# A change to a kernel

A Trainium2 kernel in raw Bass. Each change is traced through the code before it is run; then its result is given, and at the end why.

## The inputs

From the reference program:

~~~python
D_MODEL = 1024
BATCH = 1
SEQ = 256
DEPTH = 2
CHUNK = 64
HEAD_DIM = 64
SWA_HEADS = 8
SWA_KV_HEADS = 2
SWA_GROUP = SWA_HEADS // SWA_KV_HEADS
SWA_WINDOW = 128
SWA_WIN_CHUNKS = (SWA_WINDOW + CHUNK - 1) // CHUNK
RWKV_HEADS = 4
RWKV_W_RANK = 64
RWKV_A_RANK = 64
RWKV_G_RANK = 128
RWKV_GN_EPS = 64e-5
FOX_HEADS = 4
FOX_BLOCK = 128
DSA_HEADS = 4
IDX_HEADS = 4
IDX_DIM = 64
DSA_TOPK_MAX = 256
DSA_BLOCK = 128
D_FF = 2816
N_EXPERTS = 8
TOP_K = 2
D_FF_EXPERT = 1408
N_DENSE = (DEPTH + 1) // 2
N_MOE = DEPTH // 2
N_BRANCHES = 4
DN_ALPHA = (2 * DEPTH) ** 0.25
DN_BETA = (8 * DEPTH) ** -0.25
LN_EPS = 1e-5
ATTN_SCALE = HEAD_DIM ** -0.5
IDX_SCALE = IDX_DIM ** -0.5
IDX_W_SCALE = IDX_HEADS ** -0.5
SWA_Q = SWA_HEADS * HEAD_DIM
SWA_KV = SWA_KV_HEADS * HEAD_DIM
RWKV_W = RWKV_HEADS * HEAD_DIM
FOX_W = FOX_HEADS * HEAD_DIM
DSA_W = DSA_HEADS * HEAD_DIM
MIX_WIDTHS = (SWA_Q, RWKV_W, FOX_W, DSA_W)
MIX_WIDTH = SWA_Q + RWKV_W + FOX_W + DSA_W
D_IN = sum(IN_GROUPS)
def setup_inputs(seed=0):
    out = dict(first_inputs(seed))
    for name, value in second_inputs(seed + 1).items():
        if name != "x":
            out[name + "_2"] = value
    return out
def setup_inputs(seed=0):
    import zlib
    import numpy as np
    out = dict(_drawn_inputs(seed))
    spreads = {}
    factors = {'swa_sinks': 8.0,
     'rwkv_w_up': 7.309,
     'rwkv_a0': 6.648,
     'rwkv_k_k': 7.495,
     'rwkv_k_a': 3.299,
     'rwkv_gn_g': 4.112,
     'rwkv_gn_b': 6.802,
     'gate_bias': 3.128,
     'router_b': 3.87,
     'norm_mem_q_2': 8.0,
     'norm_mem_kv_2': 8.0,
     'ev_q_gain_2': 8.0,
     'ev_k_gain_2': 8.0,
     'ev_b_s_2': 4.086,
     'ev_ln_g_2': 5.612,
     'ev_ln_b_2': 8.0,
     'od_b_g_2': 8.0,
     'od_o_gain_2': 3.782,
     'xa_q_gain_2': 8.0,
     'xa_k_gain_2': 8.0}
    for name, (base, spread) in spreads.items():
        noise = np.random.default_rng([zlib.crc32(name.encode()), seed]).standard_normal(out[name].shape)
        drawn = base * np.exp(spread * noise) if base else spread * noise
        out[name] = jnp.asarray(drawn.astype(out[name].dtype))
    for name, factor in factors.items():
        out[name] = (out[name] * factor).astype(out[name].dtype)
    return out
~~~

## The kernel

This version passes the check below. Parts that the changes do not touch are left out, as marked.

~~~python
import numpy as np
import concourse.bass as bass
from concourse import mybir
from contextlib import ExitStack
P = 128
S = 256
NT = S // P
D = 1024
KT = D // P
HD = 64
DEPTH = 2
CH = 64
NCH = S // CH
DFF = 2816
FT = DFF // P
NEXP = 8
# ... lines 17 to 32 left out
NCOLS = 0
# ... lines 34 to 90 left out
def cols_units(n, jobs=1):
# ... lines 92 to 99 stand in the diff
GLA_COLS = [4, 5, 6, 7, 0, 1, 2, 3, 8, 9, 10, 11]
KMIX_COLS = [(512, 128), (2820, 64), (3204, 64)]
TOK_COLS = [(640, 128), (2304, 260), (2884, 64), (3268, 4)]
assert sum(n for _, n in TOK_COLS) == TM_COLS
# ... lines 104 to 108 left out
N_GATES = 16
# ... lines 110 to 113 left out
FFN_UNITS = [("up", 256, 1)] * FT + [("down", 2, 1)] * (FT // 2)
# ... lines 115 to 120 left out
DENSE = 3
# ... lines 122 to 124 left out
NBLK = NEXP - DENSE
# ... lines 126 to 132 stand in the diff
for _name, _units in STAGES:
    U0[_name] = len(PLACES)
    PLACES += _units
STAGE_END = {name: U0[name] + len(units) for name, units in STAGES}
def used_value(u):
    return sum(x[2] for x in PLACES[:u + 1] if x)
# ... lines 139 to 146 left out
def split_value(u):
    return sum(1 for x in PLACES[:u + 1] if x)
def following(u):
    return next((g for g in range(u + 1, len(PLACES)) if PLACES[g]), None)
def before(u, at):
    return next((g for g in range(u - 1, -1, -1) if at[g] == at[u]), None)
JOB0 = {name: used_value(U0[name] - 1) if U0[name] else 0 for name, _ in STAGES}
def attention_units():
    out = {}
    n = 0
    for stage, kinds in (("mix0", (("swa", 4), ("fox", 2), ("dsa", 2))), ("mix1", (("swa", 4), ("fox", 2), ("dsa", 2))),
                         ("ev", (("moba", 4),)), ("xa0", (("cross0", 4),)), ("xa1", (("cross1", 4),))):
        units = [(kind, h, t) for kind, heads in kinds for h in range(heads) for t in range(NT)]
        out[stage] = (n, units)
        n += len(units)
# ... lines 162 to 168 stand in the diff
for _name, _ in STAGES:
    ACT0[_name] = _n
# ... lines 171 to 186 left out
RAW_GATE = 4
# ... lines 188 to 196 left out
assert _n == PIECES * N_EVV
GLA_FILL = [4, 6, 8, 8, 10]
# ... lines 199 to 205 stand in the diff
MERGE_BANKS = (0, 1, 6, 7)
OT0 = {"mix0": 0, "mix1": 2, "ev": 4, "xa0": 8, "gla": 12, "xa1": 20}
# ... lines 208 to 210 left out
PASSES = ["ffn0", "mix1", "moe", "ln_moe", "ev", "xq0", "ffn1", "gla", "xq1", "ffn2"]
PASS_NO = {name: n for n, name in enumerate(PASSES)}
def pass_value(name, t):
# ... lines 214 to 222 stand in the diff
    fp32, i32 = mybir.dt.float32, mybir.dt.int32
# ... lines 224 to 226 left out
    with ctx:
        def sb(name, shape, dt=fp32):
            return ctx.enter_context(nc.sbuf_tensor(name, shape, dt))
        sems = {}
        def sem(name):
            if name not in sems:
                sems[name] = ctx.enter_context(nc.semaphore(name))
            return sems[name]
# ... lines 235 to 237 left out
        def sb(name, shape, dt=fp32, over=None, skip=0):
            n = int(np.prod(shape[1:]))
            if over is None:
                at[name] = place[0]
                place[0] += 4 * n
            else:
                at[name] = at[over] + 4 * skip
            return nc.alloc_sbuf_tensor_at(name, shape, dt, offset=at[name])
# ... lines 246 to 252 left out
        F = sb("F", [P, F_TILES, S])
# ... lines 254 to 276 left out
              (sb("MT1H", [P, KT, S], f32r, "WK"), sb("MT1L", [P, KT, S], f32r, "WK", 8 * S))]
# ... lines 278 to 283 stand in the diff
        PT = sb("PT", [P, 2, S])
        SELS = sb("SELS", [P, 2, NT, SLOTS], f32r, "SMX")
        SEL = sb("SEL", [P, NT, S])
# ... lines 287 to 293 left out
        TINY = sb("TINY", [P, 256])
# ... lines 295 to 301 left out
        def col(name, n=0):
            return COL[:, _AT[name] + n:_AT[name] + n + 1]
# ... lines 304 to 345 left out
        XN = wk(4096, 2048).rearrange("p (t n) -> p t n", t=NT)
# ... lines 347 to 359 left out
        MEM = OT[:, 0:8, :].rearrange("p (t x) n -> p t (x n)", t=NT)
        KTOK = MEM
# ... lines 362 to 386 left out
        def half(b):
            return bank[b][:, :].rearrange("p (h n) -> p h n", h=2)
# ... lines 389 to 395 left out
        def raw(u):
            n = RAW_AT[u]
            return part(RAW[:, n, :] if n < RING else XRAW[:, n - RING, :], u)
        def wlo(u):
            n = RAW_AT[u]
            return part(WL[:, n, :] if n < RING else XWL[:, n - RING, :], u)
        def whi(u):
            n = HIGH_AT[u]
            return part(WH[:, n, :] if n < HALF else XWH[:, n - HALF, :], u)
# ... lines 405 to 432 left out
        def _(sp):
# ... lines 434 to 444 left out
                sp.dma_start(COL[:, :], a["cols"]).then_inc(sem("params_in"), 16)
                sp.dma_start(SROW[:, :], a["srow"].partition_broadcast(P)).then_inc(sem("params_in"), 16)
                sp.dma_start(CST[:, P:NCONST], a["consts"][:, P:NCONST]).then_inc(sem("params_in"), 16)
            def free(u):
                if before(u, RAW_AT) is not None:
                    sp.wait_ge(sem("gemm_done"), used_value(before(u, RAW_AT)))
# ... lines 451 to 454 left out
            def cols(u, w, c0):
                n = PLACES[u][1]
                for k in (0, KT // 2):
                    put(u, raw(u)[:, k:k + KT // 2, :], tiled(w)[:, k:k + KT // 2, c0:c0 + n])
# ... lines 459 to 516 left out
                        sp.wait_ge(sem("gemm_done"), used_value(u0 + i) + RING * (r - 1))
# ... lines 518 to 534 left out
                        sp.wait_ge(sem("gemm_done"), used_value(U0["keys"] + N_KEYS - 1))
# ... lines 536 to 549 left out
            def simple(stage, parts, w_out, out_rows=(0, 2, 4, 6)):
                u = U0[stage]
                for w, blocks in parts:
                    for i in blocks:
                        free(u)
                        cols(u, w, 256 * i)
                        u += 1
                for r0 in out_rows:
                    free(u)
                    rows(u, tiled(w_out), r0)
                    u += 1
# ... lines 561 to 563 left out
            for j in range(N_KEYS):
                free(U0["keys"] + j)
                cols(U0["keys"] + j, a["xa_w_kv_2"][0], 256 * j)
            sp.wait_ge(sem("merge_taken"), 16 * DEPTH)
# ... lines 568 to 574 stand in the diff
                simple(f"xa{L}", [(a["xa_w_q_2"][L], range(4)), (a["xa_w_kv_2"][L], (6, 7))], a["xa_w_out_2"][L])
# ... lines 576 to 581 left out
        def _(pool):
# ... lines 583 to 596 left out
            for L in range(DEPTH):
# ... lines 598 to 615 left out
                if L == 0:
# ... lines 617 to 620 left out
                    for m in range(DEPTH):
                        pool.wait_ge(sem("mn_high"), m + 1)
                        pool.dma_start(saved[2 * m], MN[m][0][:, :, :]).then_inc(sem("mem_saved"), 16)
                        pool.wait_ge(sem("mn_low"), m + 1)
                        pool.dma_start(saved[2 * m + 1], MN[m][1][:, :, :]).then_inc(sem("mem_saved"), 16)
            pool.wait_ge(sem("mem_saved"), 80)
            pool.wait_ge(sem("merge_taken"), 16 * DEPTH)
            pool.dma_start(MKH[:, :, :], saved[0]).then_inc(sem("mt_back"), 16)
            pool.dma_start(MKL[:, :, :], saved[1]).then_inc(sem("mt_back"), 16)
# ... lines 630 to 633 left out
            pool.dma_start(INV, a["cols"][0:8, at:at + 1].rearrange("p a -> (p a)").partition_broadcast(P), allow_slow_non_contiguous=True)\
# ... lines 635 to 640 stand in the diff
            pool.wait_ge(sem("normed"), pass_value("ln_moe", 1))
            for dst, src in ((ROWS[:, 0:1024], a["ev_b_s_2"][0]), (ROWS[:, 1024:1536], a["ev_ln_g_2"][0]),
# ... lines 643 to 648 left out
            pool.wait_ge(sem("hidden_ready"), OPEN + H0["ffn1"] + FT)
            for w in range(2):
                pool.dma_start(MT[1][w][:, :, :], saved[2 + w]).then_inc(sem("mt_back"), 16)
        @block.tensor
        def _(pe):
# ... lines 654 to 661 left out
            def high_in(u, more=0):
                pe.wait_ge(sem("wh_ready"), split_value(u) + more)
            def low_in(u, more=0):
                pe.wait_ge(sem("wl_ready"), split_value(u) + more)
# ... lines 666 to 681 left out
                    pe.wait_ge(sem("proj_taken"), ACT0[stage] + i - 1)
# ... lines 683 to 697 left out
                last.then_inc(sem("gemm_done"), 1)
            def first_tok(stage, u, norm, src, free=None):
                def high(g, t):
                    for k in range(KT):
                        high_part(norm, t, k)
                        mm(half(g)[:, t, :], XTH[:, k, t * P:(t + 1) * P], whi(u + g)[:, k, :], start=(t == 0 and k == 0), stop=False,
                           skip_group_check=True)
                def low(g, t):
                    for k in range(KT):
                        low_part(norm, t, k)
                        mm(half(g)[:, t, :], XTL[:, k, t * P:(t + 1) * P], whi(u + g)[:, k, :], start=False, stop=False,
                           skip_group_check=True)
                def weight_low(g, t):
                    low_in(u + g)
                    for k in range(KT):
                        last = mm(half(g)[:, t, :], XTH[:, k, t * P:(t + 1) * P], wlo(u + g)[:, k, :], start=False, stop=(k == KT - 1),
                                  skip_group_check=True)
                    return last
                for g in range(2):
                    high_in(u + g)
                    if free is not None:
                        pe.wait_ge(*free)
                    else:
                        bank_free(stage, g)
                    high(g, 0)
                for g in range(2):
                    low(g, 0)
                weight_low(0, 0)
                transposed(norm, src, 1)
                weight_low(1, 0)
                high(0, 1)
                low(0, 1)
                weight_low(0, 1).then_inc(sem("gemm_done"), 1)
                high(1, 1)
                low(1, 1)
                weight_low(1, 1).then_inc(sem("gemm_done"), 1)
# ... lines 734 to 748 left out
                    last.then_inc(sem("gemm_done"), 1)
# ... lines 750 to 776 left out
                    last.then_inc(sem("gemm_done"), 1)
# ... lines 778 to 784 left out
            def tok(stage, u, i, free=None):
                high_in(u)
                if free is not None:
                    pe.wait_ge(*free)
                else:
                    bank_free(stage, i)
                for t in range(NT):
                    dst, tt = half(i % 2)[:, t, :], slice(t * P, (t + 1) * P)
# ... lines 793 to 795 left out
                    low_in(u)
                    for k in range(KT):
# ... lines 798 to 804 stand in the diff
                    if b0 == 0:
                        bank_free(stage, i)
                    for t in range(NT):
                        dst, tt = half(b0 + i % 2)[:, t, :], slice(t * P, (t + 1) * P)
# ... lines 809 to 813 left out
                        for k in range(KT):
                            last = mm(dst, MT[L][0][:, k, tt], wlo(u)[:, k, :], start=False, stop=(k == KT - 1))
                        if t == NT - 1:
# ... lines 817 to 823 stand in the diff
                            last = nc.tensor.transpose(half(K_BANKS[L][h])[:, e, t * P:(t + 1) * P],
                                                       (XN if L else KTOK)[:, t, h * S + e * P:h * S + (e + 1) * P], ident)
# ... lines 826 to 839 left out
                last.then_inc(sem("gemm_done"), 1)
# ... lines 841 to 850 left out
                last.then_inc(sem("gemm_done"), 1)
# ... lines 852 to 859 left out
            def last_pair(u, src, k0s, waits=None, opening=None):
                for t in range(NT):
                    for g in range(2):
# ... lines 863 to 873 left out
                        if t == 1:
                            last.then_inc(sem("gemm_done"), 1)
# ... lines 876 to 882 stand in the diff
                for t in range(NT):
                    for n, x in enumerate((MKH, MKL)):
                        for k in range(KT):
                            mm(dst[:, t, :], x[:, k, t * P:(t + 1) * P], whi(u)[:, k, :], start=(t == 0 and n == 0 and k == 0),
# ... lines 887 to 893 stand in the diff
                        last = mm(dst[:, t, :], MKH[:, k, t * P:(t + 1) * P], wlo(u)[:, k, :], start=False, stop=(k == KT - 1),
                                  skip_group_check=True)
                last.then_inc(sem("gemm_done"), 1)
# ... lines 897 to 903 left out
            def pair_scores(n, unit):
                kind, p, t = unit
                nk, qk, _, _ = pair_at(kind, p, t)
# ... lines 907 to 1037 left out
                                last.then_inc(sem("gemm_done"), 1)
# ... lines 1039 to 1051 left out
                            pe.wait_ge(sem("proj_taken"), ACT0[stage] + N_TAKEN)
# ... lines 1053 to 1186 left out
                pe.wait_ge(sem("proj_taken"), ACT0[stage] + N_TAKEN + N_GATES)
# ... lines 1188 to 1199 left out
                                last.then_inc(sem("gemm_done"), 1)
# ... lines 1201 to 1222 left out
                last.then_inc(sem("gemm_done"), 1)
# ... lines 1224 to 1255 left out
            def moe():
# ... lines 1257 to 1267 left out
                    pe.wait_ge(sem("mt_back"), 32)
# ... lines 1269 to 1312 left out
                    last.then_inc(sem("gemm_done"), 1)
# ... lines 1314 to 1318 left out
                            pe.wait_ge(sem("proj_taken"), ACT0["keys"] + N_KEYS - 1 + n)
# ... lines 1320 to 1336 left out
                        last.then_inc(sem("prep_psum"), 1)
# ... lines 1338 to 1342 left out
                        last.then_inc(sem("prep_psum"), 1)
# ... lines 1344 to 1350 left out
                    last.then_inc(sem("prep_psum"), 1)
# ... lines 1352 to 1375 left out
                    last.then_inc(sem("gemm_done"), 1)
                def down_unit(b, i):
# ... lines 1378 to 1394 left out
                    last.then_inc(sem("gemm_done"), 1)
                def scattered(b):
                    pe.wait_ge(sem("y_high"), b + 1)
                    pe.wait_ge(sem("prep_out"), PREP * (b + 1))
                    if b == 0:
                        pe.wait_ge(sem("expert_y"), DENSE)
                    for x in (YH, YL):
                        if x is YL:
                            pe.wait_ge(sem("expert_y"), DENSE + b + 1)
                        for t in range(NT):
                            for h in range(2):
                                last = mm(bank[2 + 2 * t + h][:, :], SELT[:, b % 2, t * P:(t + 1) * P], x[:, h * 512:(h + 1) * 512],
# ... lines 1407 to 1412 stand in the diff
                    for j in range(2, N_KEYS):
# ... lines 1414 to 1423 left out
                for b in range(NBLK):
                    for n in range(N_EUP):
# ... lines 1426 to 1439 left out
                        if n == 10 and b == 2:
                            pe.wait_ge(sem("prep_out"), PREP * (b + 2))
                            gains()
                    for i in range(N_CHUNKS):
                        down_unit(b, i)
# ... lines 1445 to 1459 stand in the diff
# ... lines 1460 to 1485 left out
                        pe.wait_ge(sem("proj_taken"), ACT0["ev"] + N_EV)
# ... lines 1487 to 1510 left out
                def step(i):
                    if i < 8:
                        if i % 2 == 0:
                            pe.wait_ge(sem("q_ready"), 4 * L + i // 2 + 1)
                        scores(n0 + i, units[i])
                    if i < 4:
                        for _ in range(XA_FILL[i]):
                            next(pieces)
                    if i == 1:
                        queries_turned(3)
                    if 2 <= i < 10:
                        turn(n0 + i - 2, units[i - 2])
                    if i >= 3:
                        if i == 7:
                            pe.wait_ge(sem("proj_taken"), ACT0[stage] + 2)
                        context(n0 + i - 3, units[i - 3])
                for i in range(7):
                    step(i)
                pe.wait_ge(sem("proj_taken"), ACT0[stage] + 2)
# ... lines 1530 to 1568 left out
                pe.wait_ge(sem("proj_taken"), ACT0["gla"] + 4)
# ... lines 1570 to 1613 left out
        def _(act):
            av = nc.scalar.activation
            chain = [0]
            def step(ins):
                chain[0] += 1
                ins.then_inc(sem("act_step"), 1)
                act.wait_ge(sem("act_step"), chain[0])
# ... lines 1621 to 1631 left out
            def split_high(u, loaded=0, jobs=0):
                act.wait_ge(sem(f"slot_loaded{RAW_AT[u]}"), loaded_value(u) + loaded)
                if before(u, HIGH_AT) is not None:
                    act.wait_ge(sem("gemm_done"), used_value(before(u, HIGH_AT)) + jobs)
                av(whi(u), raw(u), ACT.Copy).then_inc(sem("wh_ready"), 1)
# ... lines 1637 to 1640 left out
                av(whi(0)[:, 4:8, :], raw(0)[:, 4:8, :], ACT.Copy).then_inc(sem("wh_ready"), 1)
# ... lines 1642 to 1663 left out
            def memory_high(L):
                act.wait_ge(sem("hidden_ready"), OPEN + H0["ffn0"] + FT)
                for k in range(KT):
                    last = av(MN[L][0][:, k, :], MTN[:, k, :], ACT.Copy, scale=col(f"norm_kv{L}", k))
# ... lines 1668 to 1674 stand in the diff
                for t in range(NT):
# ... lines 1676 to 1678 left out
            def kv_out(stage, n0, L, j, first=0):
                i = n0 + j - first
                act.wait_ge(sem("gemm_done"), JOB0[stage] + i + 1)
                b = half(i % 2)
                if j < 4:
                    act.wait_ge(sem("proj_taken"), ACT0[stage] + i)
                    last = av(XN[:, :, 256 * j:256 * (j + 1)], b, ACT.Copy)
                    for t in range(NT):
                        at = 32 + 4 * t + j
                        last = av(SEL[:, t, :], b[:, t, :], ACT.Square, accum_out=TINY[:, at:at + 1])
                else:
                    last = av(KV_V[L][:, :, 256 * (j - 4):256 * (j - 3)], b, ACT.Copy)
# ... lines 1691 to 1698 stand in the diff
                    for e in range(2):
                        last = av(F[:, 16 + 2 * h + e, :], half(K_BANKS[L][h])[:, e, :], ACT.Copy, scale=col(f"xk_gain{L}", e))
                last.then_inc(sem("k_ready"), 1)
            def proj(stage, i, outs, unread=0):
                act.wait_ge(sem("gemm_done"), JOB0[stage] + i + unread + 1)
                for dst, src, fn, bias in outs:
                    last = av(dst, src, fn) if bias is None else av(dst, src, fn, bias=bias)
                last.then_inc(sem("proj_taken"), 1)
# ... lines 1707 to 1765 left out
                    act.wait_ge(sem("gemm_done"), JOB0[stage] + i + 1)
                    for e in range(2):
                        last = av(UPS[:, i, e, :], half(UP_BANKS[i][e])[:, 1, :], ACT.Copy)
                    last.then_inc(sem("proj_taken"), 1)
# ... lines 1770 to 1895 left out
            def root(name, t):
                centred = name in ("ffn0", "mix1", "moe", "ln_moe")
                if name == "ev":
                    act.wait_ge(sem("normed"), pass_value("ln_moe", t))
                else:
                    act.wait_ge(sem("summed"), NT * SUM_NO[name] + t + 1)
                if centred:
                    sq = av(SQ, X[:, t, :], ACT.Square, bias=TINY[:, 124 + t:125 + t], accum_out=TINY[:, 64 + t:65 + t])
                else:
                    sq = av(SQ if name == "ev" else XN[:, t, :], X[:, t, :], ACT.Square, accum_out=TINY[:, 64 + t:65 + t])
                step(sq)
                av(TINY[:, 66 + t:67 + t], TINY[:, 64 + t:65 + t], ACT.Sqrt, scale=1.0 / D,
                   bias=col("eps_ln" if centred else "eps_rms")).then_inc(sem("root_ready"), 1)
# ... lines 1909 to 1922 left out
                act.wait_ge(sem("gemm_done"), job + 1 + more)
# ... lines 1924 to 1949 left out
            def moe():
# ... lines 1951 to 1953 left out
                        act.wait_ge(sem("prep_psum"), PREP * b + h + 1)
# ... lines 1955 to 1957 left out
                        act.wait_ge(sem("prep_psum"), PREP * b + h + 3)
# ... lines 1959 to 1961 left out
                    act.wait_ge(sem("prep_psum"), PREP * (b + 1))
# ... lines 1963 to 1966 left out
                    act.wait_ge(sem("gemm_done"), used_value(u0 + len(EXP_UNITS) * b + min(2 * c + 1, N_EUP - 1)))
# ... lines 1968 to 1977 left out
                    act.wait_ge(sem("gemm_done"), used_value(u0 + len(EXP_UNITS) * (b + 1) - 1))
                    av(YH[:, :].rearrange("p (h n) -> p h n", h=2), PS[:, 6:8, :], ACT.Copy).then_inc(sem("y_high"), 1)
                av(TINY[:, 78:79], col("eps_rms"), ACT.Sqrt)
                keys = U0["keys"]
# ... lines 1982 to 1992 left out
                key_out(0)
                split_high(keys + 2)
# ... lines 1995 to 2005 stand in the diff
                        act.wait_ge(sem("gemm_done"), job + n + 1)
# ... lines 2007 to 2012 left out
                    for i in range(N_CHUNKS):
# ... lines 2014 to 2023 stand in the diff
                            gathered_high(0)
                for b in range(NBLK):
                    for n in range(len(EXP_UNITS)):
# ... lines 2027 to 2044 left out
                        if n == 13 and b == 2:
# ... lines 2046 to 2048 left out
                            av(COS, COS, ACT.Sin, scale=-1.0, bias=col("half_pi")).then_inc(sem("rope_table"), 1)
                        u = u0 + len(EXP_UNITS) * b + n + 2
                        if u <= STAGE_END["moe"]:
# ... lines 2052 to 2063 stand in the diff
            def ev():
# ... lines 2065 to 2093 left out
                def beside(i):
# ... lines 2095 to 2097 left out
                    if i == 7:
# ... lines 2099 to 2105 stand in the diff
                out_product(u0 + N_EV + N_EVV, 1)
            def xa(L):
# ... lines 2108 to 2111 left out
                def query_roots(i):
                    act.wait_ge(sem("gemm_done"), JOB0[stage] + i + 1)
# ... lines 2114 to 2126 left out
                    act.wait_ge(sem("gemm_done"), JOB0[stage] + 4 + j + 1)
                    av(KV_V[L][:, :, 512 + 256 * j:768 + 256 * j], half(4 + j), ACT.Copy).then_inc(sem("proj_taken"), 1)
# ... lines 2129 to 2154 left out
            def gla():
# ... lines 2156 to 2193 left out
                def out_roots(t):
                    act.wait_ge(sem("go_psum"), 2 * t + 1)
                    for h in range(4):
                        last = av(NQ[:, h * S:(h + 1) * S], half(4 + 2 * t + h // 2)[:, h % 2, :], ACT.Square,
                                  accum_out=TINY[:, 128 + 4 * t + h:129 + 4 * t + h])
                    step(last)
                    av(TINY[:, 136 + 4 * t:140 + 4 * t], TINY[:, 128 + 4 * t:132 + 4 * t], ACT.Sqrt, scale=1.0 / S,
                       bias=col("eps_rms")).then_inc(sem("go_root"), 1)
# ... lines 2202 to 2211 left out
                keys_and_values(range(0, 2))
# ... lines 2213 to 2219 stand in the diff
                out_product(u0 + N_GLA + N_KV, 1)
# ... lines 2221 to 2241 left out
        def _(dve):
# ... lines 2243 to 2245 left out
            def step(ins):
                chain[0] += 1
                ins.then_inc(sem("dve_step"), 1)
                dve.wait_ge(sem("dve_step"), chain[0])
# ... lines 2250 to 2253 left out
            def cols(t, lo, n):
                return t[:, lo:lo + n]
            def stt(out, in0, scalar, in1, op0, op1, **kw):
                return v.scalar_tensor_tensor(out=out, in0=in0, scalar=scalar, in1=in1, op0=op0, op1=op1, **kw)
            def low(u, more=0):
                dve.wait_ge(sem("wh_ready"), split_value(u) + more)
                v.tensor_tensor(wlo(u), raw(u), whi(u).bitcast(fp32), ALU.subtract).then_inc(sem("wl_ready"), 1)
            def xt_low(name, t, gain=None):
                tt = slice(t * P, (t + 1) * P)
                for b in range(2):
                    dve.wait_ge(sem("xth_ready"), 4 * NORM_NO[name] + 2 * t + b + 1)
                    four = slice(4 * b, 4 * b + 4)
                    src = bank[2 + 2 * t + b][:, :].rearrange("p (k n) -> p k n", k=4)
                    if gain is None:
                        last = v.tensor_tensor(XTL[:, four, tt], src, XTH[:, four, tt].bitcast(fp32), ALU.subtract)
                    else:
                        for i in range(4):
                            last = stt(XTL[:, 4 * b + i, tt], src[:, i, :], col(gain, 4 * b + i),
                                       XTH[:, 4 * b + i, tt].bitcast(fp32), ALU.mult, ALU.subtract)
                    last.then_inc(sem("xt_ready"), 1)
# ... lines 2274 to 2286 left out
            def memory_low(L):
                dve.wait_ge(sem("mn_high"), L + 1)
                for k in range(KT):
# ... lines 2290 to 2301 stand in the diff
            def pair_scaled(n, unit):
# ... lines 2303 to 2355 left out
                    dve.wait_ge(sem("proj_taken"), a0 + i + 1)
# ... lines 2357 to 2363 left out
                dve.wait_ge(sem("proj_taken"), a0 + 4)
# ... lines 2365 to 2415 left out
                dve.wait_ge(sem("proj_taken"), a0 + N_TAKEN)
# ... lines 2417 to 2568 left out
                                dve.wait_ge(sem("gemm_done"), used_value(gates + N_GATES - 1) + j + 1)
# ... lines 2570 to 2587 left out
            def product_done(stage, t):
# ... lines 2589 to 2592 left out
                else:
                    dve.wait_ge(sem("gemm_done"), used_value(STAGE_END[stage] - 1))
            def layer_norm(k, stage, name, u):
# ... lines 2596 to 2604 left out
                                           ALU.add, ALU.mult), "summed")
# ... lines 2606 to 2612 stand in the diff
# ... lines 2613 to 2625 left out
            def moe_norm(t):
# ... lines 2627 to 2634 left out
                yield
# ... lines 2636 to 2646 stand in the diff
            def tokens_low(t):
                dve.wait_ge(sem("tokens_high"), t + 1)
                v.tensor_tensor(XKL[:, t, :], X[:, t, :], XKH[:, t, :].bitcast(fp32), ALU.subtract)
            def residual(stage, t, name):
                product_done(stage, t)
                for h in range(2):
                    hc = slice(h * 512, (h + 1) * 512)
# ... lines 2654 to 2660 stand in the diff
                residual(former, 0, "summed")
# ... lines 2662 to 2753 left out
            def moe():
# ... lines 2755 to 2790 left out
                            dve.wait_ge(sem("gemm_done"), used_value(first + len(DENSE_UNITS) * (p + 1) - 1))
# ... lines 2792 to 2803 left out
                def dense(p):
# ... lines 2805 to 2812 left out
                    for i in range(N_CHUNKS):
# ... lines 2814 to 2817 left out
                            step(v.tensor_scalar(X[:, i - 2, :], X[:, i - 2, :], ALPHA, None, ALU.mult))
# ... lines 2819 to 2825 stand in the diff
                            signal(ins, "gains_spread")
# ... lines 2827 to 2829 left out
                def selected(b):
                    if b >= 2:
                        dve.wait_ge(sem("prep_psum"), PREP * (b - 1))
                    signal(v.tensor_tensor(SELS[:, b % 2, :, :], iota.unsqueeze(1).to_broadcast([P, NT, SLOTS]),
                                           VALL[:, :, DENSE + b:DENSE + b + 1].to_broadcast([P, NT, SLOTS]), ALU.is_equal), "sel_ready")
                def gathered_low(b):
                    for h in range(2):
                        dve.wait_ge(sem("prep_out"), PREP * b + h + 3)
                        tokens = slice((b % 2) * P, (b % 2 + 1) * P)
                        v.tensor_tensor(XTL[:, 4 * h:4 * h + 4, tokens], bank[6 + h][:, :].rearrange("p (k n) -> p k n", k=4),
                                        XTH[:, 4 * h:4 * h + 4, tokens].bitcast(fp32), ALU.subtract).then_inc(sem("xg_low"), 1)
# ... lines 2841 to 2849 left out
                def hidden_low(b, c):
                    dve.wait_ge(sem("e_high"), N_CHUNKS * b + c + 1)
                    m = EXP_DOWN[c]
                    v.tensor_tensor(EHL[:, 2 * c:2 * c + m, :], bank[c % 2][:, 0:m * P].rearrange("p (m n) -> p m n", m=m),
                                    EHH[:, 2 * c:2 * c + m, :].bitcast(fp32), ALU.subtract).then_inc(sem("e_low"), 1)
                def y_low(b):
                    dve.wait_ge(sem("y_high"), b + 1)
                    v.tensor_tensor(YL[:, :].rearrange("p (h n) -> p h n", h=2), PS[:, 6:8, :],
                                    YH[:, :].bitcast(fp32).rearrange("p (h n) -> p h n", h=2), ALU.subtract).then_inc(sem("expert_y"), 1)
# ... lines 2859 to 2861 left out
# ... lines 2862 to 2868 stand in the diff
                    dense(p)
                for b in range(NBLK):
# ... lines 2871 to 2887 left out
            def ev():
                u0 = U0["ev"]
                for i in range(4):
                    low(u0 + 2 + i)
                    dve.wait_ge(sem("proj_taken"), ACT0["ev"] + i + 1)
                    sq = NQ[:, (i % 2) * 512:(i % 2 + 1) * 512]
                    x = XN[:, :, 256 * i:256 * (i + 1)]
                    step(v.tensor_tensor(sq.rearrange("p (t n) -> p t n", t=NT), x, x, ALU.mult))
# ... lines 2896 to 2901 stand in the diff
                                            tril.unsqueeze(1).to_broadcast([P, 4, P]), ALU.mult)
# ... lines 2903 to 2933 left out
                dve.wait_ge(sem("proj_taken"), ACT0["ev"] + 6)
# ... lines 2935 to 2968 left out
                        dve.wait_ge(sem("proj_taken"), ACT0["ev"] + 8)
# ... lines 2970 to 3011 left out
            def gla():
# ... lines 3013 to 3053 left out
                        dve.wait_ge(sem("proj_taken"), ACT0["gla"] + 9 + m // 2)
# ... lines 3055 to 3078 left out
                def out_low(t):
                    for n, (lo, hi) in enumerate(PAIRS):
                        tt = slice(t * P, (t + 1) * P)
# ... lines 3082 to 3090 left out
                out_scaled(1)
# ... lines 3092 to 3098 stand in the diff
                for i in range(7, N_KV + 4):
# ... lines 3100 to 3109 left out
            layer_norm(1, "ffn0", "mix1", U0["mix1"])
            mix(1)
# ... lines 3112 to 3124 stand in the diff
            rms_norm("xa0", "ffn1", "norm_ffn0", U0["ffn1"])
            ffn("ffn1")
# ... lines 3127 to 3132 left out
def kernel(**inputs):
# ... lines 3134 to 3136 left out
    def tiles(v):
        return np.asarray(v).reshape(-1, P).T
    cols = np.zeros((P, NCOLS), np.float32)
    def put(name, block):
        cols[:, _AT[name]:_AT[name] + block.shape[1]] = block
    for L in range(DEPTH):
# ... lines 3143 to 3176 left out
~~~

## The check

Each version is built for the chip and then run in the instruction-level simulator with its race detector on. The run must end, and the outputs must be finite and agree with the reference within bounds. A version can fail by a data race, a semaphore race, a deadlock, NaN or inf, wrong values, a read of memory that it has not written, or a refusal by the build. The simulator fills memory that was never written with NaN and refuses most reads of bytes that still belong to an earlier tile.

## Change 1, to the kernel above

~~~diff
--- before.py
+++ after.py
@@ -92,8 +92,8 @@
     return [("cols", 256, jobs)] * n
 OUT_UNITS = [("down", 2, 1)] * 4
 N_EV, N_GLA, N_KV = 10, 12, 6
-N_KEYS = 4
-N_EVV = N_KV - N_KEYS
+N_KEYS = 3
+N_EVV = N_KV - N_KEYS - 1
 XA_UNITS = cols_units(4 + 2) + OUT_UNITS
 EV_COLS = [0, 1, 2, 3, 8, 9, 6, 7, 4, 5]
 EV_ROWS = [4, 6, 0, 2]
@@ -126,7 +126,7 @@
 PREP = 5
 STAGES = [("mix0", MIX_UNITS), ("ffn0", FFN_UNITS), ("mix1", MIX_UNITS), ("keys", cols_units(N_KEYS)),
           ("moe", DENSE_UNITS * DENSE + EXP_UNITS * NBLK),
-          ("ev", cols_units(N_EV + N_EVV) + OUT_UNITS), ("xa0", XA_UNITS), ("ffn1", FFN_UNITS),
+          ("key3", cols_units(1)), ("ev", cols_units(N_EV + N_EVV) + OUT_UNITS), ("xa0", XA_UNITS), ("ffn1", FFN_UNITS),
           ("gla", cols_units(N_GLA + N_KV) + OUT_UNITS), ("xa1", XA_UNITS), ("ffn2", FFN_UNITS)]
 PLACES = []
 U0 = {}
@@ -162,7 +162,7 @@
     return out
 UNITS = attention_units()
 N_TAKEN = N_FEATS + 1
-TAKEN_BY_ACT = {"mix0": N_TAKEN + N_GATES, "ffn0": 0, "mix1": N_TAKEN + N_GATES, "keys": N_KEYS, "moe": 0, "ev": N_EV + N_EVV, "xa0": 2, "ffn1": 0,
+TAKEN_BY_ACT = {"mix0": N_TAKEN + N_GATES, "ffn0": 0, "mix1": N_TAKEN + N_GATES, "keys": N_KEYS, "moe": 0, "key3": 1, "ev": N_EV + N_EVV, "xa0": 2, "ffn1": 0,
                 "gla": N_GLA + N_KV, "xa1": 2, "ffn2": 0}
 ACT0 = {}
 _n = 0
@@ -199,7 +199,7 @@
 assert sum(GLA_FILL) == PIECES * N_KV
 K_BANKS = ((2, 3, 4, 5), (0, 1, 6, 7))
 MEM_BANKS = (0, 1, 6, 7)
-KEY_BANKS = (1, 7)
+KEY_BANKS = (7, 1, 7)
 XA_FILL = [3, 3, 3, 3]
 OPEN = 2
 UP_BANKS = ((0, 1), (6, 7))
@@ -214,9 +214,11 @@
     if name in ("ln_moe", "ev"):
         return NT * PASS_NO["ln_moe"] + 2 * t + 1 + (name == "ev")
     return NT * PASS_NO[name] + t + 1
+def root_value(name, t):
+    return NT * PASS_NO[name] + t + 1
 SUMMED = [name for name in PASSES if name != "ev"]
 SUM_NO = {name: n for n, name in enumerate(SUMMED)}
-NORMED_STAGES = [name for name, _ in STAGES if name != "keys"]
+NORMED_STAGES = [name for name, _ in STAGES if name not in ("keys", "key3")]
 FRONT0 = {name: n + DENSE * (n >= 3) for n, name in enumerate(NORMED_STAGES)}
 AFTER = {name: NORMED_STAGES[n + 1] for n, name in enumerate(NORMED_STAGES[:-1])}
 def program(nc, a, out):
@@ -278,6 +280,7 @@
         MKH, MKL = sb("MKH", [P, KT, S], f32r, "G"), sb("MKL", [P, KT, S], f32r, "G", 24 * S)
         MN = [(sb("MN0H", [P, KT, S], f32r, "WK", 8 * S), sb("MN0L", [P, KT, S], f32r, "WK", 16 * S)),
               (sb("MN1H", [P, KT, S], f32r, "OT"), sb("MN1L", [P, KT, S], f32r, "G"))]
+        ML = [sb("ML0H", [P, KT, S], f32r, "F"), sb("ML0L", [P, KT, S], f32r, "F", 8 * S)]
         MTN = G[:, 0:8, :]
         saved = nc.dram_tensor("memory_halves", [2 * DEPTH, P, KT, S], f32r, kind="Internal").ap()
         SMX = sb("SMX", [P, 4, S])
@@ -568,7 +571,9 @@
             sp.wait_ge(sem("routing"), 2)
             for j in range(NEXP):
                 expert(j, sp.value_load(IDS[0:1, j:j + 1], min_val=0, max_val=NEXP - 1))
-            simple("ev", [(a["ev_w_in_2"][0], EV_COLS), (a["xa_w_kv_2"][0], range(N_KEYS, N_KV))], a["ev_w_out_2"][0], EV_ROWS)
+            free(U0["key3"])
+            cols(U0["key3"], a["xa_w_kv_2"][0], 256 * N_KEYS)
+            simple("ev", [(a["ev_w_in_2"][0], EV_COLS), (a["xa_w_kv_2"][0], range(N_KEYS + 1, N_KV))], a["ev_w_out_2"][0], EV_ROWS)
             for L in range(DEPTH):
                 if L == 1:
                     simple("gla", [(a["od_w_in_2"][0], GLA_COLS), (a["xa_w_kv_2"][1], range(N_KV))], a["od_w_out_2"][0])
@@ -635,6 +640,13 @@
                 .then_inc(sem("pos_loaded"), 16)
             pool.wait_ge(sem("gemm_done"), used_value(U0["moe"] + DENSE * len(DENSE_UNITS) - 1))
             rows("ffn", 1, 1)
+            pool.wait_ge(sem("prep_psum"), PREP * (NBLK - 1) + 2)
+            for w in range(2):
+                pool.dma_start(ML[w][:, :, :], saved[w]).then_inc(sem("mt_back"), 16)
+            first = U0["ev"]
+            pool.wait_ge(sem("wl_ready"), split_value(U0["key3"]))
+            pool.wait_ge(sem("wh_ready"), split_value(first))
+            nc.gpsimd.tensor_tensor(wlo(first), raw(first), whi(first).bitcast(fp32), ALU.subtract).then_inc(sem("wl_ready"), 1)
             pool.wait_ge(sem("gemm_done"), used_value(STAGE_END["moe"] - 1))
             for w in range(2):
                 pool.dma_start(MT[0][w][:, :, :], saved[w]).then_inc(sem("mt_back"), 16)
@@ -798,7 +810,7 @@
                         last = mm(dst, XTH[:, k, tt], wlo(u)[:, k, :], start=False, stop=(k == KT - 1))
                 last.then_inc(sem("gemm_done"), 1)
             def kv_pieces(stage, n0, L, count=N_KV, b0=0):
-                pe.wait_ge(sem("mt_back"), 32 * L + 64)
+                pe.wait_ge(sem("mt_back"), 32 * L + 96)
                 for j in range(count):
                     u, i = U0[stage] + n0 + j, n0 + j
                     high_in(u)
@@ -817,7 +829,7 @@
                             last.then_inc(sem("gemm_done"), 1)
                         yield
             def keys_turned(L):
-                pe.wait_ge(sem("k_scaled"), L + 1)
+                pe.wait_ge(sem("k_scaled"), L + 2)
                 for h in range(4):
                     for e in range(2):
                         for t in range(NT):
@@ -876,7 +888,7 @@
                         elif g == 1:
                             last.then_inc(sem("front_done"), 1)
             def key_high(j):
-                u, dst = U0["keys"] + j, half(KEY_BANKS[j % 2])
+                u, dst = U0["keys"] + j, half(KEY_BANKS[j])
                 high_in(u)
                 if j >= 2:
                     pe.wait_ge(sem("proj_taken"), ACT0["keys"] + j - 1)
@@ -887,7 +899,7 @@
                                stop=False, skip_group_check=True)
                         yield
             def key_low(j):
-                u, dst = U0["keys"] + j, half(KEY_BANKS[j % 2])
+                u, dst = U0["keys"] + j, half(KEY_BANKS[j])
                 low_in(u)
                 for t in range(NT):
                     for k in range(KT):
@@ -1407,6 +1419,22 @@
                                           start=(b == 0 and x is YH), stop=(b == NBLK - 1 and x is YL), skip_group_check=True)
                             if x is YL and b == NBLK - 1:
                                 last.then_inc(sem(("front_done", "moe_out")[t]), 1)
+                def last_key():
+                    u, dst = U0["key3"], half(6)
+                    high_in(u)
+                    pe.wait_ge(sem("mt_back"), 64)
+                    for t in range(NT):
+                        tt = slice(t * P, (t + 1) * P)
+                        for n, x in enumerate(ML):
+                            for k in range(KT):
+                                mm(dst[:, t, :], x[:, k, tt], whi(u)[:, k, :], start=(t == 0 and n == 0 and k == 0), stop=False,
+                                   skip_group_check=True)
+                    low_in(u)
+                    for t in range(NT):
+                        for k in range(KT):
+                            last = mm(dst[:, t, :], ML[0][:, k, t * P:(t + 1) * P], wlo(u)[:, k, :], start=False, stop=(k == KT - 1),
+                                      skip_group_check=True)
+                    last.then_inc(sem("gemm_done"), 1)
                 def keys_ended():
                     for _ in range(2):
                         next(highs[1])
@@ -1445,15 +1473,17 @@
                         if i == 1:
                             hidden_turned(b, N_CHUNKS - 1)
                 scattered(NBLK - 1)
+                last_key()
                 transposed("ev", XN, 0)
             def ev():
                 u0 = U0["ev"]
-                first_tok("ev", u0, "ev", XN)
+                first_tok("ev", u0, "ev", XN, (sem("proj_taken"), ACT0["key3"]))
                 for i in range(1, 6):
                     if i > 1:
                         tok("ev", u0 + i, i)
                     if i == 1:
                         pe.wait_ge(sem("gm_loaded"), 80)
+                        pe.wait_ge(sem("proj_taken"), ACT0["key3"] + 1)
                         for g in range(8):
                             last = nc.tensor.transpose(bank[6 + g // 4][:, (g % 4) * P:(g % 4 + 1) * P], WS[:, g, :], ident)
                         last.then_inc(sem("ev_psum"), 1)
@@ -1668,7 +1698,7 @@
                 last.then_inc(sem("mn_high"), 1)
             def key_out(j):
                 act.wait_ge(sem("gemm_done"), JOB0["keys"] + j + 1)
-                av(KTOK[:, :, 256 * j:256 * (j + 1)], half(KEY_BANKS[j % 2]), ACT.Copy).then_inc(sem("proj_taken"), 1)
+                av(KTOK[:, :, 256 * j:256 * (j + 1)], half(KEY_BANKS[j]), ACT.Copy).then_inc(sem("proj_taken"), 1)
             def key_squares(j):
                 if j == 0:
                     act.wait_ge(sem("proj_taken"), ACT0["keys"] + N_KEYS)
@@ -1691,8 +1721,17 @@
                 last.then_inc(sem("proj_taken"), 1)
                 if j == 3:
                     act.wait_ge(sem("proj_taken"), ACT0[stage] + i + 1)
-            def key_roots(L):
-                av(TINY[:, 40:48], TINY[:, 32:40], ACT.Sqrt, scale=1.0 / 256, bias=col("eps_rms")).then_inc(sem("k_root"), 1)
+            def key_roots(heads):
+                squares, roots = (TINY[:, c:c + 8].rearrange("p (t h) -> p t h", t=NT)[:, :, heads] for c in (32, 40))
+                av(roots, squares, ACT.Sqrt, scale=1.0 / 256, bias=col("eps_rms")).then_inc(sem("k_root"), 1)
+            def last_key_out():
+                act.wait_ge(sem("gemm_done"), JOB0["key3"] + 1)
+                b = half(6)
+                for t in range(NT):
+                    last = av(SEL[:, t, :], b[:, t, :], ACT.Square, accum_out=TINY[:, 35 + 4 * t:36 + 4 * t])
+                step(last)
+                key_roots(slice(N_KEYS, N_KEYS + 1))
+                av(KTOK[:, :, 256 * N_KEYS:256 * (N_KEYS + 1)], b, ACT.Copy).then_inc(sem("proj_taken"), 1)
             def keys_out(L):
                 act.wait_ge(sem("kt_psum"), L + 1)
                 for h in range(4):
@@ -1995,11 +2034,10 @@
                 act.wait_ge(sem("router_top"), 1)
                 av(TINY[:, 70:72], TINY[:, 68:70], ACT.Exp).then_inc(sem("router_out"), 1)
                 key_out(1)
-                split_high(keys + 3)
                 first = U0["moe"]
-                for i in range(2):
-                    key_out(2 + i)
-                    split_high(first + i)
+                split_high(first)
+                key_out(2)
+                split_high(first + 1)
                 for p in range(DENSE):
                     u, h, job = first + len(DENSE_UNITS) * p, H0["moe"] + ET * p, JOB0["moe"] + len(DENSE_UNITS) * p
                     for n in range(ET):
@@ -2014,10 +2052,10 @@
                         split_high(u + ET + i + 2)
                         if p == 0 and i < NT:
                             tokens_high(i)
-                        if p == 0 and i >= NT:
+                        if p == 0 and NT <= i < NT + N_KEYS:
                             key_squares(i - NT)
                         if p == 0 and i == N_CHUNKS - 1:
-                            key_roots(0)
+                            key_roots(slice(0, N_KEYS))
                         if p == DENSE - 1 and i == 1:
                             gathered_out(0)
                         if p == DENSE - 1 and i == 3:
@@ -2052,12 +2090,14 @@
                             split_high(u)
                 y_high(NBLK - 1)
                 av(TINY[:, 78:79], col("eps_rms"), ACT.Sqrt)
-                for name in ("ln_moe", "ev"):
-                    root(name, 0)
+                split_high(U0["ev"])
+                root("ln_moe", 0)
+                root("ln_moe", 1)
+                root("ev", 0)
                 split_high(U0["ev"] + 1)
                 xt_out("ev", 0, "norm_mix0")
-                for name in ("ln_moe", "ev"):
-                    root(name, 1)
+                root("ev", 1)
+                last_key_out()
                 xt_out("ev", 1, "norm_mix0")
             def tok_out(stage, i, c0, fn=ACT.Copy, dst=V2):
                 proj(stage, i, [(dst[:, :, c0:c0 + 256], half(i % 2), fn, None)])
@@ -2099,7 +2139,7 @@
                         ot_high(PAIRS[0:1], n0 + 4, OTWH)
                 def behind(i):
                     for j in EV_DONE[i]:
-                        kv_out("ev", N_EV, 0, N_KEYS + j, N_KEYS)
+                        kv_out("ev", N_EV, 0, N_KEYS + 1 + j, N_KEYS + 1)
                         ahead(u0 + N_EV + j + 1)
                 attention("ev", beside, behind)
                 ot_high(PAIRS[1:2], n0 + n_units, OTWH)
@@ -2213,7 +2253,7 @@
                 out_roots(1)
                 keys_and_values(range(2, 4))
                 out_high(0)
-                key_roots(1)
+                key_roots(slice(0, 4))
                 keys_and_values(range(4, 5))
                 out_high(1)
                 keys_and_values(range(5, N_KV))
@@ -2290,12 +2330,14 @@
                     last = stt(MN[L][1][:, k, :], MTN[:, k, :], col(f"norm_kv{L}", k), MN[L][0][:, k, :].bitcast(fp32),
                                ALU.mult, ALU.subtract)
                 last.then_inc(sem("mn_low"), 1)
-            def keys_scaled(L):
-                dve.wait_ge(sem("k_root"), L + 1)
-                step(v.reciprocal(TINY[:, 48:56], TINY[:, 40:48]))
+            def keys_scaled(n, keys, lo, hi):
+                dve.wait_ge(sem("k_root"), n)
+                roots, scales = (TINY[:, c:c + 8].rearrange("p (t h) -> p t h", t=NT)[:, :, lo:hi] for c in (40, 48))
+                step(v.reciprocal(scales, roots))
                 for t in range(NT):
-                    k4 = (XN if L else KTOK)[:, t, :].rearrange("p (h d) -> p h d", h=4)
-                    ins = v.tensor_tensor(k4, k4, TINY[:, 48 + 4 * t:52 + 4 * t].unsqueeze(2).to_broadcast([P, 4, S]), ALU.mult)
+                    k4 = keys[:, t, lo * S:hi * S].rearrange("p (h d) -> p h d", h=hi - lo)
+                    ins = v.tensor_tensor(k4, k4, TINY[:, 48 + 4 * t + lo:48 + 4 * t + hi].unsqueeze(2).to_broadcast([P, hi - lo, S]),
+                                          ALU.mult)
                 signal(ins, "k_scaled")
             MASK = {"swa": window, "fox": causal, "moba": causal, "dsa": SEL}
             LAYER = [0]
@@ -2606,7 +2648,7 @@
                 def centred(t):
                     step(stt(XN[:, t, :], X[:, t, :], TINY[:, 124 + t:125 + t], ROWS[:, 0:D], ALU.add, ALU.mult))
                 def scaled_up(t):
-                    dve.wait_ge(sem("root_ready"), pass_value(name, t))
+                    dve.wait_ge(sem("root_ready"), root_value(name, t))
                     step(v.reciprocal(TINY[:, 68 + t:69 + t], TINY[:, 66 + t:67 + t]))
                     signal(stt(X[:, t, :], XN[:, t, :], TINY[:, 68 + t:69 + t], ROWS[:, D:2 * D], ALU.mult, ALU.add), "normed")
                 added(0)
@@ -2636,11 +2678,11 @@
                 dve.wait_ge(sem("rows_loaded"), 32 * 2 * DEPTH)
                 step(stt(x, X[:, t, :], TINY[:, 124 + t:125 + t], ROWS[:, 0:D], ALU.add, ALU.mult))
                 yield
-                dve.wait_ge(sem("root_ready"), pass_value("ln_moe", t))
+                dve.wait_ge(sem("root_ready"), root_value("ln_moe", t))
                 step(v.reciprocal(TINY[:, 68 + t:69 + t], TINY[:, 66 + t:67 + t]))
                 signal(stt(X[:, t, :], x, TINY[:, 68 + t:69 + t], ROWS[:, D:2 * D], ALU.mult, ALU.add), "normed")
                 yield
-                dve.wait_ge(sem("root_ready"), pass_value("ev", t))
+                dve.wait_ge(sem("root_ready"), root_value("ev", t))
                 step(v.reciprocal(TINY[:, 68 + t:69 + t], TINY[:, 66 + t:67 + t]))
                 signal(v.tensor_scalar(x, X[:, t, :], TINY[:, 68 + t:69 + t], None, ALU.mult), "normed")
                 yield
@@ -2654,7 +2696,7 @@
                     ins = v.tensor_tensor(X[:, t, hc], bank[2 + 2 * t + h][:, :], X[:, t, hc], ALU.add)
                 signal(ins, name)
             def normed(name, t):
-                dve.wait_ge(sem("root_ready"), pass_value(name, t))
+                dve.wait_ge(sem("root_ready"), root_value(name, t))
                 step(v.reciprocal(TINY[:, 68 + t:69 + t], TINY[:, 66 + t:67 + t]))
                 signal(v.tensor_scalar(XN[:, t, :], X[:, t, :], TINY[:, 68 + t:69 + t], None, ALU.mult), "normed")
             def rms_norm(former, name, gain, u):
@@ -2819,7 +2861,7 @@
                         if p == 1 and i == 2:
                             selected(0)
                         if p == 1 and i == 3:
-                            keys_scaled(0)
+                            keys_scaled(1, KTOK, 0, N_KEYS)
                         if p == DENSE - 1 and i == 0:
                             for w, name in enumerate(("q_gain", "k_gain")):
                                 ins = v.tensor_scalar(SEL[:, 0, HD * w:HD * (w + 1)], ident[:, 0:HD], col(name), None, ALU.mult)
@@ -2862,7 +2904,6 @@
                 low(U0["keys"] + 1)
                 low(U0["keys"] + 2)
                 ordered()
-                low(U0["keys"] + 3)
                 low(first)
                 low(first + 1)
                 for p in range(DENSE):
@@ -2896,6 +2937,8 @@
                     ins = v.tensor_reduce(TINY[:, 128 + 8 * i:136 + 8 * i], sq.rearrange("p (x d) -> p x d", d=HD),
                                           axis=AX, op=ALU.add)
                     if i == 1:
+                        dve.wait_ge(sem("proj_taken"), ACT0["key3"] + 1)
+                        keys_scaled(2, KTOK, N_KEYS, N_KEYS + 1)
                         dve.wait_ge(sem("ev_psum"), 1)
                         for b in range(2):
                             v.tensor_tensor(WST[:, 4 * b:4 * b + 4, :], bank[6 + b][:, :].rearrange("p (i n) -> p i n", i=4),
@@ -3092,7 +3135,7 @@
                 low(u0 + N_GLA + 4)
                 low(u0 + N_GLA + 5)
                 out_low(0)
-                keys_scaled(1)
+                keys_scaled(3, XN, 0, 4)
                 out_gated(1)
                 low(u0 + N_GLA + 6)
                 out_low(1)
@@ -3112,13 +3155,12 @@
             layer_norm(2, "mix1", "moe", U0["moe"])
             moe()
             tiles = [moe_norm(t) for t in range(NT)]
-            for part in range(4):
-                next(tiles[0])
+            for t in (0, 1, 0, 0, 1, 0, 1):
+                next(tiles[t])
+            xt_low("ev", 0, "norm_mix0")
+            next(tiles[1])
+            dve.wait_ge(sem("wl_ready"), split_value(U0["ev"]))
             low(U0["ev"] + 1)
-            next(tiles[1])
-            xt_low("ev", 0, "norm_mix0")
-            for part in range(1, 4):
-                next(tiles[1])
             xt_low("ev", 1, "norm_mix0")
             ev()
             xa(0, "ev")
~~~

### Trace

1. Hunks in order.
   - Constants: `N_KEYS` 4→3; `N_EVV` = 6-3-1 = 2, unchanged; a one-unit stage `key3` sits between moe and ev, with one ACT take; `KEY_BANKS = (7, 1, 7)`.
   - `root_value` is added; `key3` leaves `NORMED_STAGES`.
   - `ML` is laid over F tiles 0-15.
   - SP loads key3's weights. Pool issues two `ML` loads on `mt_back` and does one subtraction on gpsimd.
   - PE: `kv_pieces` waits 32L+96, `keys_turned` waits L+2, `last_key` uses bank 6, and ev gets new waits.
   - ACT: `key_roots` takes a slice, `last_key_out` is added, splits and roots are reordered.
   - DVE: `keys_scaled(n, keys, lo, hi)`, `root_value` waits, tail reordered.

2. Is the key count consistent? `key_high(2)` waits for `proj_taken` at `ACT0["keys"] + 1`, so key 0 has left bank 7 before key 2 starts there. The dense wait `ACT0["keys"] + N_KEYS - 1 + n` becomes +2 for n=0 (key 1, bank 1) and +3 for n=1 (key 2, bank 7). Before, the same waits covered keys 2 and 3 in the same banks, so the bank swap matches. The earlier user of bank 7 before key 0 is in left-out lines.

3. Do the column groups agree? Squares go to columns 32+4t+h. `key_roots(slice(0, 3))` reads h=0..2 of each t; `last_key_out` writes 35 and 39, then `step(last)`, then roots h=3. `keys_scaled(1, KTOK, 0, 3)` uses scale columns 48+4t to 51+4t, and `(2, KTOK, 3, 4)` uses 51 and 55. Every column has a writer. `k_root` runs 1, 2, 3; `k_scaled` runs 1, 2, 3, against waits of 2 (L=0) and 3 (L=1).

4. Does the reordered norm tail count correctly? Each `moe_norm` has four parts. DVE order is t0p1, t1p1, t0p2, t0p3, t1p2, t0p4, t1p3, then `xt_low`, then t1p4. `normed` rises ln0, ev0, ln1, ev1, which is what `pass_value` numbers. ACT's roots go ln0, ln1, ev0, ev1; `root_value` gives 7, 8, 9, 10 with pass numbers 3 and 4. Root ln1 needs the second `summed`, signalled before t0p3 waits. Root ev0 needs the first `normed`, raised in t0p3. No cycle arises.

5. Can the wait on `wl_ready` hang? Pool waits for `split_value(U0["key3"])` and for `wh_ready` at ev's first unit. ACT's loop bound `u <= STAGE_END["moe"]` now ends at key3, and `split_high(U0["ev"])` follows `y_high(NBLK - 1)`. DVE's loop that lowers key3 is left out. Pool adds its increment only after DVE's, and DVE waits for it before `low(U0["ev"] + 1)`, so those writers are serialized. The gpsimd operands `wlo`, `raw`, `whi` are SBUF weights, legal there, since only PSUM is closed to that engine. `whi` being ready implies that `raw` is loaded.

6. Is bank 6 free for `last_key`? The last expert's output lies in `PS[:, 6:8, :]`. `scattered(NBLK - 1)` makes PE wait for `y_high` and for `expert_y` at DENSE+NBLK, so ACT and DVE have both read it. The first matmul has `start` at t=0, n=0, k=0; the t=1 half then overwrites cleared bits. ACT's reads end at `proj_taken` key3+1, which PE awaits before the transposes into banks 6 and 7.

7. Who else holds F tiles 0-15 while `ML` lands? The declarations of the token halves are left out. The load waits for `PREP * (NBLK - 1) + 2`, that is 22 with NBLK=5. An exact check of that overlay needs unseen lines, so nothing is concluded from it.

8. Next, `mt_back`. Its increments from Pool are MKH and MKL (total 32), ML[0] and ML[1] (total 64), MT[0]'s two halves (total 96), MT[1]'s two (128). The new wait is `pe.wait_ge(sem("mt_back"), 64)` in `last_key`. Can only the ML loads complete it? That needs the MT[0] loads to be issued after ML has landed, or after PE has passed the wait.

9. Between the two issues Pool waits for `wl_ready` at key3, `wh_ready` at ev's first unit, performs the subtraction, and waits for `gemm_done` at `used_value(STAGE_END["moe"] - 1)`. The first comes from DVE's weight split, the second from ACT after the last `y_high`, the third from the last down unit on PE. None reads `ML` and none waits for `mt_back` at 64. `last_key` comes after that down unit: PE still does `scattered(NBLK - 1)` before it reaches the wait. So MT[0] may be issued while PE has not yet passed it, and nothing holds Pool until ML is in.

10. Run it with numbers. MKH and MKL are complete, since moe's earlier wait of 32 precedes: value 32. Four loads may now be in flight, each worth 16. Counted in whole increments, ML[0] gives 48 and one MT[0] half gives 64; on a chip partial engine increments can mix to the same sum while ML[1] is still landing. The wait passes and PE would multiply stale `ML`. Does issue order on the Pool queue rescue it? The Trainium skill, in its page on DMA, says that DMAs through one queue are not ordered in completion, and that two DMAs in flight sharing a semaphore can pass the wait for the first one early; it asks for one semaphore per in-flight slot. The order is therefore not established.

11. Was the former arrangement exposed likewise? There MT[0] was issued after the moe's last `gemm_done`, which follows PE's wait of 32, and the next wait, 64, had nothing later in flight: MT[1] waits for `hidden_ready` of ffn1, well after ev. The change inserts an intermediate total with a later pair not gated by it. `kv_pieces` at 96 remains sound, because MT[1] comes later still.

12. Weighing: counts, banks, roots and scales close. The open fault is the wait for 64 on `mt_back`, which MT[0]'s increments can also meet. In timing ML likely lands long before, so values would probably be right, yet the ordering is missing on the printed lines. The forecast is a semaphore race, with some chance that the checker treats one queue's DMAs as ordered and the version passes.

Verdict before the run: it fails with a semaphore race (chance of passing: 36 in 100).

### Result

The version failed with a semaphore race.

~~~text
SemaphoreRace: Pool (I-2402) increments semaphore 128:mt_back from 64 to 80 and is not ordered after PE (I-11816)'s wait for it >= 64, which can be met by Pool (I-2396) (incremented it to 48), Pool (I-2397) (incremented it to 64) and also by Pool (I-2397) (incremented it to 64) and this update: on hardware the wait may pass after either.
~~~

## Trying a fix

Steps 8 to 10 found this fault: Pool I-2402 is an MT[0] load raising mt_back from 64 to 80, I-2396 and I-2397 are the ML loads, and PE I-11816 is last_key's wait. Pool must see 64 before it issues MT[0]; no new semaphore is needed.

~~~diff
--- before.py
+++ after.py
@@ -649,4 +649,5 @@
             nc.gpsimd.tensor_tensor(wlo(first), raw(first), whi(first).bitcast(fp32), ALU.subtract).then_inc(sem("wl_ready"), 1)
             pool.wait_ge(sem("gemm_done"), used_value(STAGE_END["moe"] - 1))
+            pool.wait_ge(sem("mt_back"), 64)
             for w in range(2):
                 pool.dma_start(MT[0][w][:, :, :], saved[w]).then_inc(sem("mt_back"), 16)
~~~

With the added wait, both MT[0] increments come after all four that make 64, so they are ordered after everything PE's wait counts. The totals 96 and 128 stay as they are. The ML loads need nothing from Pool's later instructions, so no cycle arises. The remaining risk is a second fault that the race hid, likely in the overlay of ML on F or in the reordered norm tail, whose neighbours are left out. Chance of passing: 80 in 100.

The patched version passed the check.

The run confirms that the race on `mt_back` is gone and that the check reports nothing behind it; the patched version was not run on a chip. The patch cures the fault, and gives up issuing the `MT[0]` loads while `ML` is landing. The cause's "must see 64" is too strong: a Pool wait on `gemm_done` for `used_value(U0["key3"])` would also order them. The forecast's overlay risk was a guess at left-out lines.

## Why change 1 failed

An increment that a wait does not count is safe when it is ordered after the wait, or after all the increments counted; the patch supplies the second order. The Trainium skill's DMA page reports early passes when DMAs in flight share a semaphore. Before the change, PE's 32 wait preceded the `gemm_done` that released `MT[0]`. On a chip the failing version's `last_key` might multiply `ML` bytes that have not landed (not run).

The trace in hindsight. The forecast was right. Steps 8 to 10 decided it. Step 10 took `ML[0]` with an `MT[0]` half; the message takes the other `ML` half with one, to the same sum. Step 3's "48+4t to 51+4t" holds only as slice bounds: the last scale column used there is 50+4t.

Step 2's earlier user of bank 7, step 3's squares, step 4's `summed` signal, step 5's DVE loop over key3 and step 7's F overlay rested on left-out lines. The patched version leaves all of these as they were, so its pass settles them for the simulator only.

To carry over. When a change adds a wait at an intermediate total of a semaphore shared by several DMA loads, check that every later load on it is issued only after something proving that wait has passed, or that the increments it counts have all arrived.
